# A change to a kernel

A Trainium2 kernel in Tile. Each change is traced through the code before it is run; then its result is given, and at the end why.

## The inputs

From the reference program:

~~~python
D_MODEL = 1024
BATCH = 1
SEQ = 1024
DEPTH = 1
ML_H = 4
ML_HD = D_MODEL // 8
ML_W = ML_H * ML_HD
ML_CONV = 4
ML_CHUNK = 64
ATT_H = 8
ATT_KV = 2
ATT_HD = 64
ATT_W = ATT_H * ATT_HD
WINDOW = 128
ATT_BLOCK = WINDOW
ROPE_THETA = 10000.0
MIX_W = ML_W + ATT_W
IN_COLS = 4 * ML_W + 2 * ML_H + ATT_W + 2 * ATT_KV * ATT_HD
D_FF = 2816
FFN_CONV = 3
N_MOD = 6
RMS_EPS = 1e-6
kernel_name = "hybrid_mlstm_swa_convffn_layer"
_drawn_inputs = setup_inputs
def setup_inputs(seed: int = 0) -> dict:
    key = jax.random.key(seed)
    ks = jax.random.split(key, 24)
    f32 = jnp.float32
    nrm = lambda k, shp, s: jax.random.normal(k, shp, f32) * s
    gain = lambda k, shp: 1.0 + 0.05 * jax.random.normal(k, shp, f32)
    L = DEPTH
    f_bias = jnp.linspace(3.0, 6.0, ML_H, dtype=f32)[None, :] + nrm(ks[7], (L, ML_H), 0.1)
    return {
        "x": nrm(ks[0], (BATCH, SEQ, D_MODEL), 1.0),
        "c": nrm(ks[1], (BATCH, D_MODEL), 1.0),
        "w_ada": nrm(ks[2], (L, D_MODEL, N_MOD * D_MODEL), 0.5 * D_MODEL ** -0.5),
        "b_ada": nrm(ks[3], (L, N_MOD * D_MODEL), 0.02),
        "pre_mix_g": gain(ks[4], (L, D_MODEL)),
        "w_in": nrm(ks[5], (L, D_MODEL, IN_COLS), D_MODEL ** -0.5),
        "ml_conv_w": nrm(ks[6], (L, ML_CONV, 2 * ML_W), ML_CONV ** -0.5),
        "ml_conv_b": nrm(ks[8], (L, 2 * ML_W), 0.02),
        "ml_i_b": nrm(ks[9], (L, ML_H), 0.1),
        "ml_f_b": f_bias,
        "ml_norm_g": gain(ks[10], (L, ML_H, ML_HD)),
        "attn_sinks": nrm(ks[11], (L, ATT_H), 1.0),
        "attn_norm_g": gain(ks[12], (L, ATT_W)),
        "w_out": nrm(ks[13], (L, MIX_W, D_MODEL), MIX_W ** -0.5),
        "post_mix_g": gain(ks[14], (L, D_MODEL)),
        "pre_ffn_g": gain(ks[15], (L, D_MODEL)),
        "w_up": nrm(ks[16], (L, D_MODEL, 2 * D_FF), D_MODEL ** -0.5),
        "ffn_conv_w": nrm(ks[17], (L, FFN_CONV, 2 * D_FF), FFN_CONV ** -0.5),
        "ffn_conv_b": nrm(ks[18], (L, 2 * D_FF), 0.02),
        "w_down": nrm(ks[19], (L, D_FF, D_MODEL), D_FF ** -0.5),
        "post_ffn_g": gain(ks[20], (L, D_MODEL)),
    }
def setup_inputs(seed=0):
    import zlib
    import numpy as np
    out = dict(_drawn_inputs(seed))
    spreads = {}
    factors = {'pre_mix_g': 3.941,
     'ml_conv_b': 64.0,
     'ml_i_b': 200.0,
     'ml_norm_g': 7.908,
     'attn_sinks': 22.9,
     'attn_norm_g': 4.366,
     'post_mix_g': 4.058,
     'pre_ffn_g': 2.942,
     'ffn_conv_b': 7.449,
     'post_ffn_g': 4.208}
    for name, (base, spread) in spreads.items():
        noise = np.random.default_rng([zlib.crc32(name.encode()), seed]).standard_normal(out[name].shape)
        drawn = base * np.exp(spread * noise) if base else spread * noise
        out[name] = __import__('jax').numpy.asarray(drawn.astype(out[name].dtype))
    for name, factor in factors.items():
        out[name] = (out[name] * factor).astype(out[name].dtype)
    return out
~~~

## The kernel

This version passes the check below. Parts that the changes do not touch are left out, as marked.

~~~python
import math
from contextlib import ExitStack
import numpy as np
import concourse.bass as bass
import concourse.tile as tile
from concourse import mybir
from concourse._compat import with_exitstack
F32 = mybir.dt.float32
F32R = mybir.dt.float32r
AF = mybir.ActivationFunctionType
ALU = mybir.AluOpType
AX = mybir.AxisListType
PSUM = bass.MemoryType.PSUM
DRAM = bass.MemoryType.DRAM
P = 128
D = 1024
S = 1024
NB = S // P
KD = D // P
# ... lines 20 to 24 left out
EPS = 1e-6
NEG = -1e30
C_BADA = 0
C_PREMIX = C_BADA + 48
C_PREFFN = C_PREMIX + 8
# ... lines 30 to 36 left out
NCOL = C_FCB + 2 * NFF
K_ID = 0
K_COS = K_ID + 128
K_SIN = K_COS + 256
NCONST = K_SIN + 256
VG = 264
VW = HD + 2
ATT0 = ML_H * VW
MIXC = ATT0 + 512
@with_exitstack
def layer_kernel(
# ... lines 48 to 56 stand in the diff
    w_up: bass.AP,
    w_down: bass.AP,
    cols: bass.AP,
    rows: bass.AP,
    consts: bass.AP,
    out: bass.AP,
    dbg=None,
):
    nc = tc.nc
    V, A, G, T = nc.vector, nc.scalar, nc.gpsimd, nc.tensor
    def f(ap):
        return ap.bitcast(F32)
    def bc(ap, axis, shape):
        return ap.unsqueeze(axis).to_broadcast(shape)
    def split(hi, lo, src, eng=V):
        return A.copy(hi, src), eng.tensor_tensor(lo, src, f(hi), op=ALU.subtract)
    def mm3(ps, lh, ll, rh, rl, first, last):
        T.matmul(ps, lh, rh, start=first, stop=False)
        T.matmul(ps, lh, rl, start=False, stop=False)
        return T.matmul(ps, ll, rh, start=False, stop=last)
    def rstd_of(dst, ssq, n):
        G.tensor_scalar(dst, ssq, 1.0 / n, EPS, op0=ALU.mult, op1=ALU.add)
        G.tensor_tensor(dst, dst, neghalf[:, : dst.shape[1]], op=ALU.pow)
    cp = ctx.enter_context(tc.tile_pool(name="const", bufs=1))
    drp = ctx.enter_context(tc.tile_pool(name="scratch", bufs=1, space=DRAM))
    ident = cp.tile([P, P], F32, name="ident")
    cv = cp.tile([P, NCOL], F32, name="cv")
    rw = cp.tile([P, 16], F32, name="rw")
    ones = cp.tile([P, P], F32, name="ones")
    neghalf = cp.tile([P, 8], F32, name="neghalf")
    mod = cp.tile([P, 48], F32, name="mod")
    gains = cp.tile([P, 4, 8], F32, name="gains")
    nsink = cp.tile([P, 8], F32, name="nsink")
    g_mix, g_ffn, p_mix, p_ffn = (gains[:, i, :] for i in range(4))
    g_dram = drp.tile([2, D], F32, name="g_dram")
    u_dram = drp.tile([2, 32, P], F32, name="u_dram")
    x1_dram = drp.tile([S, D], F32, name="x1_dram")
    hp = ctx.enter_context(tc.tile_pool(name="hT", bufs=1))
    mixp = ctx.enter_context(tc.tile_pool(name="mix", bufs=1))
    wp = ctx.enter_context(tc.tile_pool(name="w", bufs=1))
    px = ctx.enter_context(tc.tile_pool(name="psum_x", bufs=1, space=PSUM))
    adap = tc.alloc_tile_pool(name="ada", bufs=1, side="right")
    py = tc.alloc_tile_pool(name="psum_y", bufs=1, space=PSUM)
    mm = lambda name: px.tile([P, 512], F32, tag="mm", bufs=2, name=name)
    pB = lambda name: px.tile([P, 512], F32, tag="B", bufs=2, name=name)
    pA = lambda name: py.tile([P, 512], F32, tag="A", bufs=2, name=name)
    pC = lambda name: py.tile([P, 512], F32, tag="C", bufs=2, name=name)
    def block_tile(b, name):
        return mixp.tile([P, MIXC], F32, tag=f"mix{b}", name=name)
    def transposed_pair(i, name):
        return tuple(hp.tile([P, KD, 512], F32R, tag=f"{part}{i}", name=f"{name}{part}{i}") for part in ("hi", "lo"))
    def w_raw(name):
        return wp.tile([P, 4 * VG], F32, tag="raw", bufs=3, name=name)
    def w_pair(name):
        return tuple(wp.tile([P, 4 * VG], F32R, tag=part, bufs=3, name=f"{name}{part}") for part in ("hi", "lo"))
    rests = {}
    def w_unit(src, w, name, engs=(V,), dst=None):
        raw = w_raw(f"{name}raw")
        nc.sync.dma_start(raw[:, :w], src)
        hi, lo = (dst or w_pair)(name)
        n = w // len(engs)
        for i, eng in enumerate(engs):
            s = slice(i * n, (i + 1) * n)
            rests[name] = split(hi[:, s], lo[:, s], raw[:, s], eng)[1]
        return hi, lo
    cb = adap.tile([P, D], F32, name="cb")
    ubk = adap.tile([P, 4 + S], F32, name="ubk")
    yp = tc.alloc_tile_pool(name="first_qk", bufs=1, side="right")
# ... lines 125 to 133 stand in the diff
    def ada_sum(j, w):
        return V.scalar_tensor_tensor(w, w, 0.5, cb, op0=ALU.mult, op1=ALU.mult, accum_out=mod[:, j : j + 1])
    def behind(dma, mm_):
        tc.add_manual_dep(dma.ins, mm_.ins.name, mybir.DependencyInfo(mybir.DependencyClass.Sync, mybir.DependencyReason.DATA), reason="load in step")
    def order(later, earlier):
        tc.add_manual_dep(later.ins, earlier.ins.name, mybir.DependencyInfo(mybir.DependencyClass.NoSync, mybir.DependencyReason.DATA), reason="order")
    def mod_shift(part, k0, k1):
        s = slice(8 * part + k0, 8 * part + k1)
        V.tensor_tensor(mod[:, s], mod[:, s], cv[:, C_BADA + 8 * part + k0 : C_BADA + 8 * part + k1], op=ALU.add)
    def mod_gain(dst, part, base, k0, k1, plus):
        mod_shift(part, k0, k1)
        V.scalar_tensor_tensor(
            dst[:, k0:k1], mod[:, 8 * part + k0 : 8 * part + k1], plus,
            cv[:, base + k0 : base + k1], op0=ALU.add, op1=ALU.mult,
        )
    units = []
    NU = 22
    def ensure(n):
        while len(units) < min(n, NU):
            u = len(units)
            if u in (4, 5):
                units.append(w_unit(w_vg[u - 4], 4 * VG, f"w{u}"))
            else:
                units.append(w_unit(w_in[u if u < 4 else u - 2], 1024, f"w{u}"))
    front = tc.manual_schedule()
    front.__enter__()
    hT = [transposed_pair(i, "hT") for i in range(2)]
# ... lines 161 to 179 stand in the diff
            raw = w_raw(f"w{u}raw")
            units.append(w_pair(f"w{u}"))
            first.append((raw, *units[u]))
        c = slice(512 * i, 512 * (i + 1))
        nc.sync.dma_start(first[u][0][:, c], w_in[u][:, c])
    def first_split(u, i):
# ... lines 186 to 200 stand in the diff
    ada_pair(1)
    first_load(0, 1)
    first_load(1, 1)
# ... lines 204 to 295 stand in the diff
        if k and k + 3 < KD:
# ... lines 297 to 305 stand in the diff
        next(sums, None)
        if k == 0:
            for u in range(2):
                for do in first_split(u, 1):
                    do()
        ensure({1: 3, 3: 4}.get(k, 0))
    ada_left = list(range(16, 48))
    def ada_bg(pool, after=None):
        j = ada_left.pop(0)
        did = ada_sum(j, ada_load(j, pool.tile([P, D], F32, tag="w", bufs=2, name=f"ada{j}")))
# ... lines 316 to 318 left out
    def token_group(u, n, evac):
        (h0, l0), (h1, l1) = units[u], units[u + 1]
        uh = [h0[:, : 4 * n].rearrange("p (k n) -> p k n", k=4), h1[:, : 4 * n].rearrange("p (k n) -> p k n", k=4)]
        ul = [l0[:, : 4 * n].rearrange("p (k n) -> p k n", k=4), l1[:, : 4 * n].rearrange("p (k n) -> p k n", k=4)]
        pairs = [(b, h) for p in (0, NB - 2) for h in range(2) for b in (p, p + 1)]
        todo = pairs[:4] + [(b, h) for b in range(2, NB - 2) for h in range(2)] + pairs[4:]
        tiles = {}
        for b, h in todo:
            hi, lo = hT[b // 4]
            ts = slice((b % 4) * P, (b % 4 + 1) * P)
            if b not in tiles:
                tiles[b] = mm(f"tg{u}_{b}")
            ps = tiles[b]
            for k in range(4 * h, 4 * h + 4):
                ends[u, b] = mm3(ps[:, :n], hi[:, k, ts], lo[:, k, ts], uh[h][:, k % 4, :], ul[h][:, k % 4, :], k == 0, k == KD - 1)
            if h:
                evac(b, ps)
    pkv = [p(f"kv{i}") for i in range(2) for p in (pA, pC)]
    pv = [p(f"v{i}") for i in range(2) for p in (mm, pB)]
    def passes(k):
        if k == 0:
            return [(n, b) for t in range(2) for n in range(2) for b in range(4 * t, 4 * t + 4)]
        return [(n, b) for n in ((0, 1) if k < KD - 1 else (1, 0)) for b in range(NB)]
    for k in range(KD):
        h_chunk(k)
        for n, b in passes(k):
                hi, lo = hT[b // 4]
                ts = slice((b % 4) * P, (b % 4 + 1) * P)
                uh, ul = (part[:, (k % 4) * 256 : (k % 4 + 1) * 256] for part in units[2 * (k // 4) + n])
                ps = (pkv, pv)[n][b // 2][:, 256 * (b % 2) : 256 * (b % 2 + 1)]
                mm3(ps, hi[:, k, ts], lo[:, k, ts], uh, ul, k == 0 and b % 2 == 0, k == KD - 1 and b % 2 == 1)
    V.tensor_scalar(nsink, rw[:, 8:16], -1.0, None, op0=ALU.mult)
    front.__exit__(None, None, None)
    ap0.release()
    mix = [block_tile(b, f"mix{b}") for b in range(NB)]
    vscale = 0.25 / math.sqrt(HD)
    def mix_v(b):
        return mix[b][:, :ATT0].rearrange("p (h v) -> p h v", h=ML_H)
    def mix_chunk(b, k):
        return mix_v(b)[:, k, :HD] if k < ML_H else mix[b][:, ATT0 + (k - ML_H) * P : ATT0 + (k - ML_H + 1) * P]
    ap_ = tc.alloc_tile_pool(name="att", bufs=1, side="right")
    khi = ap_.tile([P, S], F32R, name="khi")
    klo = ap_.tile([P, S], F32R, name="klo")
    vat = ap_.tile([P, NB, 2, 65], F32, name="vat")
    G.memset(vat[:, :, :, 64:65], 1.0)
    trig = ap_.tile([P, 2, NB, 32], F32, name="trig")
# ... lines 365 to 367 left out
    def rope(dst, src, b, nh):
        cb_ = cos[:, b, :].unsqueeze(1).unsqueeze(1).to_broadcast([P, nh, 2, 32])
        sb_ = sin[:, b, :].unsqueeze(1).to_broadcast([P, nh, 32])
        ta = ap_.tile([P, 256], F32, tag="ra", bufs=2, name=f"ra{b}_{nh}")
        tb = ap_.tile([P, 256], F32, tag="rb", bufs=2, name=f"rb{b}_{nh}")
        ta = ta[:, : nh * 64].rearrange("p (h t f) -> p h t f", h=nh, t=2)
        tb = tb[:, : nh * 64].rearrange("p (h t f) -> p h t f", h=nh, t=2)
        V.tensor_tensor(ta, src, cb_, op=ALU.mult)
        V.tensor_tensor(tb[:, :, 0, :], src[:, :, 1, :], sb_, op=ALU.mult)
        V.tensor_tensor(tb[:, :, 1, :], src[:, :, 0, :], sb_, op=ALU.mult)
        G.tensor_tensor(dst[:, :, 0, :], ta[:, :, 0, :], tb[:, :, 0, :], op=ALU.subtract)
        G.tensor_tensor(dst[:, :, 1, :], ta[:, :, 1, :], tb[:, :, 1, :], op=ALU.add)
    krs = {}
    def k_turn(b):
        ps = pkv[b // 2][:, 256 * (b % 2) : 256 * (b % 2 + 1)]
# ... lines 383 to 385 left out
        A.copy(vat[:, b, :, :64], ps[:, P : 2 * P].rearrange("p (v d) -> p v d", v=2))
    def k_split(b):
        pk = pB(f"pk{b}")
        T.transpose(pk[:, :P], krs[b][:, :P], ident)
        ts = slice(b * P, (b + 1) * P)
        split(khi[:, ts], klo[:, ts], pk[:, :P])
    later = ap_.tile([P, P], F32, name="later")
    G.memset(later, 1.0)
    G.affine_select(later, later, pattern=[[1, P]], compare_op=ALU.is_ge, fill=0.0, base=-1, channel_multiplier=-1)
    rsta = cp.tile([P, NB], F32, name="rsta")
    marks = []
    def att_front(gi, b, ps):
        qr = ap_.tile([P, 256], F32, tag="qr", bufs=2, name=f"qr{gi}_{b}")
        rope(qr.rearrange("p (h t f) -> p h t f", h=4, t=2),
             ps[:, :256].rearrange("p (h t f) -> p h t f", h=4, t=2), b, 4)
        pq = pB(f"pq{gi}_{b}")
        for i in range(2):
            T.transpose(pq[:, i * P : (i + 1) * P], qr[:, i * P : (i + 1) * P], ident)
        qhi = ap_.tile([P, 256], F32R, tag="qhi", bufs=2, name=f"qhi{gi}_{b}")
        qlo = ap_.tile([P, 256], F32R, tag="qlo", bufs=2, name=f"qlo{gi}_{b}")
        A.activation(qhi, pq[:, :256], AF.Copy, scale=0.125)
        marks.append(V.scalar_tensor_tensor(qlo, pq[:, :256], 0.125, f(qhi), op0=ALU.mult, op1=ALU.subtract))
        ngm = ap_.tile([P, 4], F32, tag="ngm", bufs=3, name=f"ngm{gi}_{b}")
        mx = ap_.tile([P, 4], F32, tag="mx", bufs=3, name=f"mx{gi}_{b}")
        es = ap_.tile([P, 4], F32, tag="es", bufs=4, name=f"es{gi}_{b}")
        sinks = rw[:, 8:16].rearrange("p (v j) -> p j v", v=2)[:, 2 * gi : 2 * gi + 2, :]
        nsk = nsink.rearrange("p (v j) -> p j v", v=2)[:, 2 * gi : 2 * gi + 2, :]
        sm = ap_.tile([P, 4, P], F32, tag="sm", bufs=4, name=f"sm{gi}_{b}")
        kn = P if b == 0 else 2 * P
        ks = slice((b + 1) * P - kn, (b + 1) * P)
        pss = [pA(f"s{gi}_{b}_{v}")[:, : 2 * kn].rearrange("p (j k) -> p j k", j=2) for v in range(2)]
        for i in range(2):
            for n, (qt, kt) in enumerate(((qhi, khi), (qhi, klo), (qlo, khi))):
                for v in range(2):
                    r = slice(64 * v, 64 * v + 64)
                    T.matmul(pss[v][:, i, :], qt[r, i * P : (i + 1) * P], kt[r, ks], start=n == 0, stop=n == 2)
        smv = sm.rearrange("p (j v) k -> p v j k", v=2)
        for v in range(2):
            si = smv[:, v]
            if b == 0:
                A.copy(si, pss[v])
                G.affine_select(si, si, pattern=[[0, 2], [-1, P]], compare_op=ALU.is_ge, fill=NEG, base=0, channel_multiplier=1)
            else:
                A.copy(si, pss[v][:, :, P:])
                V.copy_predicated(si, bc(later.bitcast(mybir.dt.uint32), 1, [P, 2, P]), pss[v][:, :, :P])
        V.tensor_reduce(mx, sm, axis=AX.X, op=ALU.max)
        V.scalar_tensor_tensor(ngm.rearrange("p (j v) -> p j v", v=2), mx.rearrange("p (j v) -> p j v", v=2), -1.0, nsk, op0=ALU.mult, op1=ALU.min)
        for i in range(4):
            A.activation(sm[:, i, :], sm[:, i, :], AF.Exp, bias=ngm[:, i : i + 1])
# ... lines 435 to 437 left out
    def att_back(gi, b, sm, den):
        pt = pB(f"pt{gi}_{b}").rearrange("p (a b) -> p a b", a=4)
        for i in range(4):
            T.transpose(pt[:, i, :], sm[:, i, :], ident)
        pT = ap_.tile([P, 4, P], F32, tag="pT", bufs=4, name=f"pT{gi}_{b}")
        A.copy(pT, pt)
        pTs = [(pT, vat[:, max(b - 1, 0)])]
        if b:
            pN = ap_.tile([P, 4, P], F32, tag="pT", bufs=4, name=f"pN{gi}_{b}")
            G.affine_select(pN, pT, pattern=[[0, 4], [1, P]], compare_op=ALU.is_ge, fill=0.0, base=0, channel_multiplier=-1)
            G.affine_select(pT, pT, pattern=[[0, 4], [-1, P]], compare_op=ALU.is_ge, fill=0.0, base=-1, channel_multiplier=1)
# ... lines 449 to 461 left out
        if gi == 1:
            sq = ap_.tile([P, 4, P], F32, tag="sm", bufs=4, name=f"asq{b}")
# ... lines 464 to 511 left out
    R = 32
# ... lines 513 to 520 left out
    V.tensor_scalar(tB, tA, 2.0, None, op0=ALU.add)
    V.reciprocal(tB, tB)
    V.tensor_tensor(tA, tA, tB, op=ALU.mult)
    V.tensor_tensor(tB, tA, tA, op=ALU.mult)
# ... lines 525 to 527 left out
    V.scalar_tensor_tensor(tC, tC, 1.0, tA, op0=ALU.add, op1=ALU.mult)
    V.tensor_scalar(tA, gf_, 0.0, None, op0=ALU.min)
    V.scalar_tensor_tensor(tC, tC, -2.0, tA, op0=ALU.mult, op1=ALU.add)
    def gates_rows():
# ... lines 532 to 543 left out
        V.tensor_tensor(arow, irow, brow, op=ALU.subtract)
        V.tensor_tensor_scan(crow, arow, arow, NEG, op0=ALU.max, op1=ALU.max)
        t1 = cut(736, R)
        t2 = cut(768, R)
# ... lines 548 to 564 left out
        A.activation(erow, urow, AF.Exp, bias=mprev)
        for i, r in enumerate((urow, erow)):
            nc.sync.dma_start(u_dram[i], r)
        V.tensor_tensor(brow, urow, brow, op=ALU.subtract)
# ... lines 569 to 571 left out
        A.activation(wrow, arow, AF.Exp, bias=urow[:, P - 1 : P])
# ... lines 573 to 588 left out
    lp = tc.alloc_tile_pool(name="ml", bufs=1, side="right")
    def conv_chunk(u, ch, name):
        hi, lo = units[u]
        hi = hi[:, :1024].rearrange("p (k n) -> p k n", k=8)
        lo = lo[:, :1024].rearrange("p (k n) -> p k n", k=8)
        kind, h = name[0], ch % 4
        if kind == "q":
            ub = wp.tile([P, 4 + S], F32, tag="ub", bufs=1, name=f"ub{name}")
# ... lines 597 to 610 left out
        A.activation(z, y, AF.Tanh, scale=0.5)
        V.scalar_tensor_tensor(y, z, 1.0, y, op0=ALU.add, op1=ALU.mult)
        return y
    def ml_head(h, q, k):
        ub = lp.tile([P, 2, NB, P], F32, tag="U", bufs=2, name=f"U{h}")
# ... lines 616 to 623 left out
        for g in range(2):
# ... lines 625 to 634 left out
            for i in range(4):
                bs = slice((4 * g + i) * P, (4 * g + i + 1) * P)
                T.matmul(pS[:, i * P : (i + 1) * P], k[:, bs], q[:, bs], start=True, stop=True)
                T.transpose(pK[:, i * P : (i + 1) * P], k[:, bs], ident)
            sq = lp.tile([P, 4, P], F32, tag="sq", bufs=2, name=f"sq{h}_{g}")
# ... lines 640 to 706 left out
    def row_broadcast(i, name, after=None):
        t = wp.tile([P, 4 + S], F32, tag="ub", name=name)[:, :D]
# ... lines 709 to 717 left out
    for k in range(KD):
        raw = w_raw(f"woraw{k}")
        nc.sync.dma_start(raw[:, :D], w_out[k * P : (k + 1) * P, :])
        wo.append([op.tile([P, D], F32R, name=f"wo{part}{k}") for part in ("hi", "lo")])
        split(*wo[k], raw[:, :D], G if k % 2 == 0 else V)
    o_group(u + 2, 1)
    py = tc.alloc_tile_pool(name="psum_z", bufs=1, space=PSUM)
    pU = lambda name: py.tile([P, D], F32, tag="u", bufs=2, name=name)
    halves = [slice(512 * h, 512 * (h + 1)) for h in range(2)]
    ssb = cp.tile([P, 2, NB], F32, name="ssb")
    rsb = cp.tile([P, 2, NB], F32, name="rsb")
# ... lines 729 to 731 left out
    F = [hp.tile([P, KD, 512], F32, tag=tag, name=f"F{i}") for i, tag in enumerate(("hi1", "lo1"))]
    def mix_t(b):
        mhi, mlo = (t[:, :D].rearrange("p (a b) -> p a b", a=KD) for t in w_pair(f"mt{b}"))
        for h in range(2):
            ps = pB(f"mtp{b}_{h}")
            for i in range(4):
                k = 4 * h + i
                T.transpose(ps[:, i * P : (i + 1) * P], mix_chunk(b, k), ident)
            for i in range(4):
                k = 4 * h + i
                gc = cv[:, C_MIXG + k : C_MIXG + k + 1]
                A.activation(mhi[:, k, :], ps[:, i * P : (i + 1) * P], AF.Copy, scale=gc)
                V.scalar_tensor_tensor(mlo[:, k, :], ps[:, i * P : (i + 1) * P], gc, f(mhi[:, k, :]), op0=ALU.mult, op1=ALU.subtract)
# ... lines 745 to 751 left out
    def w_slot(n, name):
        if n < 2 * EARLY:
            tag = ("hi", "lo")[n % 2]
        elif n < 2 * EARLY + 5:
            tag = "hi"
        else:
# ... lines 758 to 762 left out
            tag = "hi"
        return wp.tile([P, 4 * VG], F32R, tag=tag, bufs=3, name=name)[:, :D].rearrange("p (a b) -> p a b", a=2)
    def up_raw(j, v, when=0):
        if (j, v, when) not in raws:
            raws[j, v, when] = w_raw(f"fu{j}_{v}_{when}")[:, :D]
            nc.sync.dma_start(raws[j, v, when], w_up[2 * j + v])
        return raws[j, v, when]
    def up_tees(j):
        if j not in tees:
            g, v = up_raw(j, 0), up_raw(j, 1)
            t12, t34 = (mixp.tile([P, MIXC], F32, tag=f"mix{3 + i}", name=f"T{j}_{i}") for i in range(2))
            t = [t12[:, :512], t12[:, 512:D], t34[:, :512], t34[:, 512:D]]
            b11, b21, b12, b22 = g[:, :512], g[:, 512:], v[:, :512], v[:, 512:]
            V.tensor_tensor(t[0], b12, b11, op=ALU.subtract)
            V.tensor_tensor(t[1], b22, t[0], op=ALU.subtract)
            V.tensor_tensor(t[2], b22, b12, op=ALU.subtract)
            V.tensor_tensor(t[3], b21, t[1], op=ALU.subtract)
            tees[j] = t
        return tees[j]
    def fensure(n):
        for at in range(len(wq), min(n, len(flat))):
# ... lines 784 to 793 left out
            w = w_slot(at, f"w{j}_{i}")
            splits.append(split(w[:, 0], w[:, 1], src))
            wq[j, i] = w
    def half_tiles(tag, name):
        t = mixp.tile([P, MIXC], F32, tag=tag, name=name)
        return t[:, :512], t[:, 512:D]
    PAIR = (("mix1", "mix2"), ("mix5", "mix6"), ("mix3", "mix4"), ("mix1", "mix2"))
    def pair_sums(b):
        ts = slice(b * P, (b + 1) * P)
        f11, f12, f21, f22 = F[0][:, :4, ts], F[0][:, 4:, ts], F[1][:, :4, ts], F[1][:, 4:, ts]
        s1, s2, s3, s4 = (t.rearrange("p (a b) -> p a b", a=4) for i in PAIR[b] for t in half_tiles(i, f"s{i}_{b}"))
        V.tensor_tensor(s1, f21, f22, op=ALU.add)
        V.tensor_tensor(s2, s1, f11, op=ALU.subtract)
        V.tensor_tensor(s3, f11, f21, op=ALU.subtract)
        V.tensor_tensor(s4, f12, s2, op=ALU.subtract)
        return s1, s2, s3, s4
    def rstd(dst, ssq):
        V.tensor_scalar(dst, ssq, 1.0 / D, EPS, op0=ALU.mult, op1=ALU.add)
        G.tensor_tensor(dst, dst, neghalf[:, :1], op=ALU.pow)
    sums = []
    mts = [mix_t(0)]
    for b in range(NB):
        if b + 1 < NB:
            mts.append(mix_t(b + 1))
        mhi, mlo = mts[b]
        if b >= NB - 3:
            fensure(2 * (b - NB + 4))
        xb = w_raw(f"xr{b}")[:, :D]
        nc.sync.dma_start(xb, x[b * P : (b + 1) * P, :])
        y = pU(f"y{b}")
        for cs in halves:
            for k in range(KD):
                mm3(y[:, cs], mhi[:, k, :], mlo[:, k, :], wo[k][0][:, cs], wo[k][1][:, cs], k == 0, k == KD - 1)
        m = 0 if b == 6 else b
        t = block_tile(m, f"t{b}")[:, :D]
        A.activation(t, y, AF.Square, accum_out=ssb[:, 0, b : b + 1])
        rstd(rsb[:, 0, b : b + 1], ssb[:, 0, b : b + 1])
        t = block_tile(m, f"ty{b}")[:, :D]
        V.scalar_tensor_tensor(t, y, rsb[:, 0, b : b + 1], g1b, op0=ALU.mult, op1=ALU.mult)
        V.tensor_tensor(xb, xb, t, op=ALU.add)
        nc.scalar.dma_start(x1_dram[b * P : (b + 1) * P, :], xb)
        t = block_tile(m, f"tq{b}")[:, :D]
        A.activation(t, xb, AF.Square, accum_out=ssb[:, 1, b : b + 1])
        rstd(rsb[:, 1, b : b + 1], ssb[:, 1, b : b + 1])
        t = block_tile(m, f"tn{b}")[:, :D]
        V.tensor_scalar(t, xb, rsb[:, 1, b : b + 1], None, op0=ALU.mult)
        ts = slice((b % 4) * P, (b % 4 + 1) * P)
        for h in range(2):
            ps = mm(f"ht{b}_{h}")
            th = t[:, 512 * h : 512 * (h + 1)]
            for i in range(4):
                T.transpose(ps[:, i * P : (i + 1) * P], th[:, i * P : (i + 1) * P], ident)
            for i in range(4):
                k = 4 * h + i
                e, src = F[b // 4][:, k, ts], ps[:, i * P : (i + 1) * P]
                if h == 0:
                    V.tensor_scalar(e, src, g_ffn[:, k : k + 1], mod[:, 24 + k : 25 + k], op0=ALU.mult, op1=ALU.add)
                else:
                    A.activation(e, src, AF.Identity, bias=mod[:, 24 + k : 25 + k], scale=g_ffn[:, k : k + 1])
            if b < 4:
                a = (A11, A12)[h]
                split(a[:, 0, :, ts], a[:, 1, :, ts], F[0][:, 4 * h : 4 * h + 4, ts])
# ... lines 856 to 861 stand in the diff
        ts = slice(b * P, (b + 1) * P)
        for s, dst in zip(sums[b], (S1, S2, S3, S4)):
            cast, rest = split(dst[:, 0, :, ts], dst[:, 1, :, ts], s)
            if b == 0:
                order(cast, splits[2 * EARLY - 1][0])
                order(rest, splits[2 * EARLY - 1][1])
    left = {1: A11, 2: A12, 3: S4, 5: S1, 6: S2, 7: S3}
    hist = []
    def up_product(ps, j, i, first, last):
        fensure(flat.index((j, i)) + 6)
        w, a = wq[j, i], left[i]
        for k in range(4):
            ks = slice(k * P, (k + 1) * P)
            st, en = first and k == 0, last and k == 3
            T.matmul(ps, w[:, 0, ks], a[:, 0, k, :], start=st, stop=False, skip_group_check=True)
            T.matmul(ps, w[:, 0, ks], a[:, 1, k, :], start=False, stop=False, skip_group_check=True)
            ends = T.matmul(ps, w[:, 1, ks], a[:, 0, k, :], start=False, stop=en, skip_group_check=True)
        hist.append(ends)
    def conv3(src, ch, t):
        w = lambda i: cv[:, C_FCW + 3 * ch + i : C_FCW + 3 * ch + i + 1]
        A.activation(t, src, AF.Identity, bias=cv[:, C_FCB + ch : C_FCB + ch + 1], scale=w(2))
        for tap in (1, 0):
            sh = 2 - tap
            V.scalar_tensor_tensor(t[:, sh:], src[:, : S - sh], w(tap), t[:, sh:], op0=ALU.mult, op1=ALU.add)
    NP = 11
    a_dram = drp.tile([7, NP, P, 512], F32, name="a_dram")
    PLANE = {1: 0, 7: 1, 2: 2, 4: 3, 5: 4, 6: 5, 3: 6}
    aT = {}
    def ff_tile(tag, name):
        pool, kw = (wp, dict(bufs=1)) if tag == "ub" else (wp, dict(bufs=3)) if tag == "lo" else (mixp, {})
        n = {"ub": 4 + S, "lo": 4 * VG}.get(tag, MIXC)
        return pool.tile([P, n], F32, tag=tag, name=name, **kw)[:, :D]
    gate_c = {}
    def up_early(j):
        ps = pB(f"e{j}")
        ug = ff_tile(("mix0", "ub", "lo", "lo")[j], f"ug{j}")
        up_product(ps, j, 1, True, True)
        A.copy(ug[:, 512:], ps)
        up_product(ps, j, 2, False, True)
# ... lines 901 to 907 stand in the diff
            ug = gate_c[j]
            T.matmul(px_, ident, ug[:, 512:], start=True, stop=True, skip_group_check=True)
        else:
            ug = ff_tile("mix0", f"ug{j}")
            pz = pB(f"Z{j}")
            up_product(px_, j, 1, True, True)
            A.copy(p1, px_)
            up_product(pz, j, 2, True, True)
            V.tensor_tensor(ug[:, :512], p1, pz, op=ALU.add)
        up_product(px_, j, 6, False, True)
        u2 = p1
        A.copy(u2, px_)
        up_product(py_, j, 5, True, True)
        A.copy(p5, py_)
        up_product(px_, j, 7, False, True)
        V.tensor_tensor(uv[:, 512:], p5, px_, op=ALU.add)
        up_product(py_, j, 3, False, True)
        V.tensor_tensor(uv[:, :512], u2, py_, op=ALU.add)
        up_product(px_, j, 4, False, True)
        A.copy(ug[:, 512:], px_)
        yv = ff_tile("mix5", f"yv{j}")
        yg = ff_tile("mix7" if j % 2 else ("mix6", "ub")[j // 2 % 2], f"yg{j}")
        conv3(uv, NFF + j, yv)
        conv3(ug, j, yg)
        A.activation(yg, yg, AF.Gelu_apprx_tanh)
        V.tensor_tensor(yg, yg, yv, op=ALU.mult)
        aT[j] = yg
        if j % 2:
# ... lines 936 to 938 left out
            tags = ("lo", "ub") if j == 1 else ("lo", "lo") if j < NFF - 1 else ("mix3", "mix4")
            s12, s4 = ff_tile(tags[0], f"s12_{r}"), ff_tile(tags[1], f"s4_{r}")[:, :512]
            V.tensor_tensor(s12[:, :512], a21, a22, op=ALU.add)
            V.tensor_tensor(a21, a11, a21, op=ALU.subtract)
            V.tensor_tensor(s12[:, 512:], s12[:, :512], a11, op=ALU.subtract)
            V.tensor_tensor(s4, a12, s12[:, 512:], op=ALU.subtract)
# ... lines 945 to 951 left out
    sums.append(pair_sums(3))
# ... lines 953 to 958 left out
    sp.release()
    dp = tc.alloc_tile_pool(name="down", bufs=1, side="right")
    STREAM = AHEAD = 5
    rb = {}
    HOME = {5: "hi0", 6: "hi0", 7: "lo0", 8: "lo0", 0: "hi1", 1: "hi1"}
    def resident(r):
        if r not in rb:
            if r in HOME:
                mates = [q for q in HOME if HOME[q] == HOME[r]]
                t = hp.tile([P, 2, 4, 512], F32, tag=HOME[r], name=f"rb{r}")
                rb.update({q: t[:, n] for n, q in enumerate(mates)})
            else:
                rb[r] = dp.tile([P, 4, 512], F32, name=f"rb{r}")
        return rb[r]
# ... lines 973 to 979 stand in the diff
        i = n % 10
        if i >= 6:
            return wslots["l"][:, i - 6]
        return wp.tile([P, 4 * VG], F32R, tag=("hi", "lo")[i % 2], bufs=3, name=name)[:, :D].rearrange("p (a b) -> p a b", a=2)
    def d_source(i, r):
        if i == 1:
            a = aT[NFF - 2][:, :512]
            if r < STREAM or r < NP - 1:
                t = w_raw(f"ra{i}_{r}")[:, :D]
# ... lines 989 to 992 left out
            return a, w
        if (i, r) not in araw:
            t = w_raw(f"ra{i}_{r}")[:, :D].rearrange("p (a c) -> p a c", a=2)
            n = min(2, NP - r)
            nc.sync.dma_start(t[:, :n], a_dram[PLANE[i], r : r + n].rearrange("a p c -> p a c"))
            for m in range(n):
                araw[i, r + m] = t[:, m]
        q = resident(r)
        if i == 2:
# ... lines 1002 to 1017 stand in the diff
            a, w = d_source(i, r)
            pair = []
            for part, src in (("A", a), ("B", w)):
                t = d_slot(f"{part}{i}_{r}")
                split(t[:, 0], t[:, 1], src)
                pair.append(t)
            uq[i, r] = pair
    def d_unit(ps, i, r, first, last, tbs):
        a, w = uq[i, r]
        for tb in tbs:
            ts = slice(tb * P, (tb + 1) * P)
            T.matmul(ps[tb], a[:, 0, ts], w[:, 0], start=first and r == 0, stop=False, skip_group_check=True)
            T.matmul(ps[tb], a[:, 0, ts], w[:, 1], start=False, stop=False, skip_group_check=True)
            ends = T.matmul(ps[tb], a[:, 1, ts], w[:, 0], start=False, stop=last and r == NP - 1, skip_group_check=True)
        hist.append(ends)
    def d_product(ps, i, first, n=NP):
        for r in range(n):
# ... lines 1035 to 1042 stand in the diff
    for tb in range(4):
        A.copy(sn[tb], X[tb])
    Z = d_banks("dz")
    d_product(Z, 2, True)
    y0 = [dp.tile([P, D], F32, name=f"y0_{tb}") for tb in range(4)]
    c22 = [dp.tile([P, 512], F32, name=f"c22_{tb}") for tb in range(4)]
# ... lines 1049 to 1061 stand in the diff
    for tb in range(4):
        V.tensor_tensor(c22[tb], s5[tb], X[tb], op=ALU.add)
        A.activation(s5[tb], c22[tb], AF.Square, accum_out=ssb[:, 1, 4 + tb : 5 + tb])
        V.tensor_scalar(ssb[:, 1, 4 + tb : 5 + tb], ssb[:, 1, 4 + tb : 5 + tb], D * EPS, None, op0=ALU.add)
        V.tensor_tensor(c22[tb], c22[tb], g2b[:, 512:], op=ALU.mult)
        x1s.append(ff_tile(f"mix{4 + tb}", f"x1_{tb}"))
        behind(nc.sync.dma_start(x1s[tb], x1_dram[tb * P : (tb + 1) * P, :]), hist[-1])
# ... lines 1069 to 1074 stand in the diff
        densure(units.index((4, r)) + 1)
    for tb in range(4):
        junk = ff_tile("mix0", f"junk{tb}")
        rs = rsb[:, 0, tb : tb + 1]
        A.activation(junk, y0[tb], AF.Square, accum_out=ssb[:, 0, tb : tb + 1])
        rstd_of(rs, ssb[:, 0, tb : tb + 1], D)
        V.tensor_tensor(y0[tb], y0[tb], g2b, op=ALU.mult)
        V.scalar_tensor_tensor(y0[tb], y0[tb], rs, x1s[tb], op0=ALU.mult, op1=ALU.add)
        nc.sync.dma_start(out[tb * P : (tb + 1) * P, :], y0[tb])
    x1s = []
# ... lines 1085 to 1095 stand in the diff
        V.tensor_scalar(rs, s2[:, 0:1], s2[:, 1:2], 1.0 / D, op0=ALU.add, op1=ALU.mult)
        G.tensor_tensor(rs, rs, neghalf[:, :1], op=ALU.pow)
        for h, src in enumerate((yg, c22[tb])):
# ... lines 1099 to 1105 stand in the diff
    half = 32
    inv = (10000.0 ** (-np.arange(half) / half)).astype(np.float32)
    ang = np.arange(S, dtype=np.float32)[:, None] * inv[None, :]
    for base, fn in ((K_COS, np.cos), (K_SIN, np.sin)):
        t = fn(ang.astype(np.float64)).astype(np.float32).reshape(NB, P, half)
        k[:, base : base + NB * half] = t.transpose(1, 0, 2).reshape(P, NB * half)
    return k
def _columns(v):
    return v.reshape(-1, P).T
def _layout(inputs):
    g = {n: np.asarray(a) for n, a in inputs.items()}
    w_in = g["w_in"][0]
    qk, vm, om, gt, qa, ka, va = np.split(w_in, [1024, 1536, 2048, 2056, 2568, 2696], axis=1)
    heads = [0, 4, 1, 5, 2, 6, 3, 7]
    qa = np.concatenate([qa[:, 64 * h : 64 * h + 64] for h in heads], axis=1)
    half_units = lambda w: w.reshape(2, 4, P, w.shape[1]).transpose(0, 2, 1, 3).reshape(2, P, -1)
    chunk_unit = lambda w: w.reshape(1, KD, P, w.shape[1]).transpose(0, 2, 1, 3).reshape(1, P, -1)
    w_vg = half_units(np.concatenate([vm[:, :256], gt], axis=1))
    pair = [half_units(np.concatenate([ka, va], axis=1)), half_units(vm[:, 256:])]
    parts = [w[i : i + 1] for i in range(2) for w in pair]
    parts += [half_units(qa[:, :256]), half_units(qa[:, 256:])]
    for h in range(ML_H):
        parts.append(chunk_unit(qk[:, 128 * h : 128 * h + 128]))
        parts.append(chunk_unit(qk[:, 512 + 128 * h : 512 + 128 * h + 128]))
    for p in range(2):
        parts.append(half_units(om[:, 256 * p : 256 * p + 256]))
    w_up = g["w_up"][0].reshape(KD, P, 2, NFF, P).transpose(3, 2, 1, 0, 4).reshape(2 * NFF, P, D)
    cv = np.concatenate(
        [
            _columns(g["b_ada"][0]),
            _columns(g["pre_mix_g"][0]),
            _columns(g["pre_ffn_g"][0]),
            _columns(g["post_mix_g"][0]),
            _columns(g["post_ffn_g"][0]),
            _columns(g["ml_norm_g"][0].reshape(-1)),
            _columns(g["attn_norm_g"][0]),
            g["ml_conv_w"][0].reshape(4, 8, P).transpose(2, 1, 0).reshape(P, 32),
            _columns(g["ml_conv_b"][0]),
            g["ffn_conv_w"][0].reshape(3, 2 * NFF, P).transpose(2, 1, 0).reshape(P, 6 * NFF),
            _columns(g["ffn_conv_b"][0]),
# ... lines 1146 to 1161 stand in the diff
        "w_up": w_up,
        "w_down": g["w_down"][0],
        "cols": cv,
        "rows": rows,
        "consts": _constants(),
    }
def kernel(**inputs):
    import concourse.bacc as _bacc
    from concourse.bass_utils import run_bass_kernel_spmd as _run
    nc = _bacc.Bacc("TRN2", target_bir_lowering=False, num_devices=1)
    arrays, args = {}, []
    for name, a in _layout(inputs).items():
        a = np.ascontiguousarray(a)
        arrays[f"in_{name}_dram"] = a
        args.append(nc.dram_tensor(f"in_{name}_dram", a.shape, mybir.dt.from_np(a.dtype), kind="ExternalInput").ap())
    args.append(nc.dram_tensor("out_dram", (S, D), F32, kind="ExternalOutput").ap())
# ... lines 1178 to 1180 left out
    return r.results[0]["out_dram"].reshape(1, S, D)
~~~

## The check

Each version is built for the chip and then run in the instruction-level simulator with its race detector on. The run must end, and the outputs must be finite and agree with the reference within bounds. A version can fail by a data race, a semaphore race, a deadlock, NaN or inf, wrong values, a read of memory that it has not written, or a refusal by the build. The simulator fills memory that was never written with NaN and refuses most reads of bytes that still belong to an earlier tile. Tile gives a tile its slot at its first write; tiles of one tag take their slots in the order in which the code first writes them, while other ready work may be reordered; a deadlock over slots is found when the kernel is built.

## Change 1, to the kernel above

~~~diff
--- before.py
+++ after.py
@@ -48,9 +48,9 @@
     ctx: ExitStack,
     tc: tile.TileContext,
     x: bass.AP,
+    xt: bass.AP,
     w_ada: bass.AP,
     c: bass.AP,
-    ccol: bass.AP,
     w_vg: bass.AP,
     w_in: bass.AP,
     w_out: bass.AP,
@@ -125,9 +125,10 @@
     ap0 = tc.alloc_tile_pool(name="start", bufs=1, side="right")
     xT = ap0.tile([P, KD, S], F32, name="xT")
     ch8, th8 = (ap0.tile([KD, P], F32, name=n) for n in ("ch8", "th8"))
-    cc8, tc8 = (ap0.tile([P, KD], F32, name=n) for n in ("cc8", "tc8"))
+    eps = ap0.tile([P, 1], F32, name="eps")
     V.memset(ones, 1.0)
     V.memset(neghalf, -0.5)
+    V.memset(eps, EPS)
     def ada_load(j, w):
         nc.sync.dma_start(w, w_ada[j * P : (j + 1) * P, :])
         return w
@@ -161,19 +162,20 @@
     ssq = cp.tile([P, NB], F32, name="ssq")
     rst = cp.tile([P, NB], F32, name="rst")
     gb = cp.tile([P, KD], F32, name="gb")
-    xs = [block_tile(b, f"x{b}")[:, :D] for b in range(NB)]
-    def x_load(b):
-        nc.sync.dma_start(xs[b], x[b * P : (b + 1) * P, :])
-    def ada_tile(i, j):
-        i = i if i < 10 else (i - 10) ^ 1
-        if i < 2:
+    sqs = [block_tile(i, f"sq{i}")[:, :D] for i in range(2)]
+    acc = block_tile(2, "acc")[:, :D]
+    rbc = block_tile(3, "rbc")[:, :D]
+    def x_load(k):
+        nc.sync.dma_start(xT[:, k, :], xt[k * P : (k + 1) * P, :])
+    def ada_tile(k, i, j):
+        if k % 4 == 0:
             return ap0.tile([P, D], F32, tag=f"w{i}", name=f"ada{j}")
-        return block_tile(i - 2, f"ada{j}")[:, :D]
+        return block_tile((4, 6, 0)[k % 4 - 1] + i, f"ada{j}")[:, :D]
     adas = {}
     def ada_pair(k, which=(0, 1)):
         for i in which:
             j = (8 + k, k)[i]
-            adas[j] = ada_load(j, ada_tile(2 * k + i, j))
+            adas[j] = ada_load(j, ada_tile(k, i, j))
     first = []
     def first_load(u, i):
         if len(first) <= u:
@@ -186,15 +188,12 @@
         raw, hi, lo = (t[:, 512 * i : 512 * (i + 1)] for t in first[u])
         return lambda: A.copy(hi, raw), lambda: V.tensor_tensor(lo, raw, f(hi), op=ALU.subtract)
     nc.scalar.dma_start(ch8, c.rearrange("o (k m) -> (o k) m", k=KD))
-    nc.scalar.dma_start(cc8, ccol)
     x_load(0)
     nc.sync.dma_start(ident, consts[:, K_ID : K_ID + P])
-    for b in range(1, 6):
-        x_load(b)
+    for k in range(1, KD):
+        x_load(k)
+    ada_pair(0, (0,))
     nc.sync.dma_start(cv, cols)
-    ada_pair(0, (0,))
-    x_load(6)
-    x_load(7)
     ada_pair(0, (1,))
     first_load(0, 0)
     first_load(1, 0)
@@ -204,92 +203,81 @@
     ada_pair(2)
     nc.sync.dma_start(rw, rows.to_broadcast([P, 16]))
     ada_pair(3)
-    def x_square(b):
-        A.activation(hT[1][1][:, 6:8, :], xs[b].rearrange("p (a b) -> p a b", a=2), AF.Square, accum_out=ssq[:, b : b + 1])
-        rstd_of(rst[:, b : b + 1], ssq[:, b : b + 1], D)
-    xps = {}
-    def x_turn(b):
-        V.tensor_scalar(xs[b], xs[b], rst[:, b : b + 1], None, op0=ALU.mult)
-        for h in range(2):
-            ps = xps[b, h] = (mm, pB)[h](f"xtp{b}")
-            for i in range(4):
-                T.transpose(ps[:, i * P : (i + 1) * P], xs[b][:, (4 * h + i) * P : (4 * h + i + 1) * P], ident)
-    def x_evac(b, h, copy):
-        copy(xT[:, 4 * h : 4 * h + 4, b * P : (b + 1) * P], xps[b, h].rearrange("p (a b) -> p a b", a=4))
     def shift_gain(k):
         c = slice(k, k + 1)
         V.tensor_tensor(mod[:, c], mod[:, c], cv[:, C_BADA + k : C_BADA + k + 1], op=ALU.add)
         V.scalar_tensor_tensor(g_mix[:, c], mod[:, 8 + k : 9 + k], cv[:, C_PREMIX + k : C_PREMIX + k + 1], gb[:, c], op0=ALU.mult, op1=ALU.add)
+    halves_ = [slice(512 * t, 512 * (t + 1)) for t in range(2)]
+    def h_scale(k, ts, r):
+        V.scalar_tensor_tensor(xT[:, k, ts], xT[:, k, ts], g_mix[:, k : k + 1], r, op0=ALU.mult, op1=ALU.mult)
     def h_part(k, t):
-        c = slice(k, k + 1)
-        hk = xT[:, k, 512 * t : 512 * (t + 1)]
+        hk = xT[:, k, halves_[t]]
         hi, lo = (part[:, k, :] for part in hT[t])
+        sh = mod[:, k : k + 1]
         return (
-            lambda: A.activation(hk, hk, AF.Identity, bias=mod[:, c], scale=g_mix[:, c]),
-            lambda: V.tensor_scalar(hk, hk, g_mix[:, c], mod[:, c], op0=ALU.mult, op1=ALU.add),
-            lambda: A.copy(hi, hk),
-            lambda: V.tensor_tensor(lo, hk, f(hi), op=ALU.subtract),
+            lambda: A.activation(hi, hk, AF.Identity, bias=sh),
+            lambda: V.scalar_tensor_tensor(lo, hk, sh, f(hi), op0=ALU.add, op1=ALU.subtract),
         )
-    C_, D_ = A.copy, V.tensor_copy
-    x_square(0)
+    def x_square(k, ts):
+        A.activation((acc if k == 0 else sqs[k % 2])[:, ts], xT[:, k, ts], AF.Square)
+    def x_add(k, ts):
+        V.tensor_tensor(acc[:, ts], acc[:, ts], sqs[k % 2][:, ts], op=ALU.add)
+    whole = slice(0, S)
+    x_square(0, whole)
     A.activation(th8, ch8, AF.Tanh, scale=0.5)
     V.scalar_tensor_tensor(ch8, th8, 1.0, ch8, op0=ALU.add, op1=ALU.mult)
-    A.activation(tc8, cc8, AF.Tanh, scale=0.5)
-    V.scalar_tensor_tensor(cc8, tc8, 1.0, cc8, op0=ALU.add, op1=ALU.mult)
-    V.tensor_scalar(cc8, cc8, 0.5, None, op0=ALU.mult)
-    x_turn(0)
-    x_square(1)
-    x_turn(1)
-    x_square(2)
-    x_evac(0, 1, D_)
-    mps = []
-    def ada_product(j):
-        if not mps:
-            mps.append(pA("mod0"))
-        for k in range(KD):
-            T.matmul(mps[0][:, j : j + 1], adas[j][:, k * P : (k + 1) * P], cc8[:, k : k + 1], start=k == 0, stop=k == KD - 1)
-    for b in range(2, NB):
-        x_turn(b)
-        if b + 1 < NB:
-            x_square(b + 1)
-        x_evac(b - 2, 0, C_)
-        x_evac(b - 1, 1, D_ if b < 6 else C_)
-        if b == 4:
-            V.scalar_tensor_tensor(gb, cv[:, C_BADA + 8 : C_BADA + 16], 1.0, cv[:, C_PREMIX : C_PREMIX + 8], op0=ALU.add, op1=ALU.mult)
-        if b == 4:
-            ada_product(8)
-        if b == 5:
-            ada_product(0)
-    x_evac(6, 0, C_)
     cbs = []
     for h in range(2):
-        cbs.append(pA(f"cb{h}"))
+        cbs.append((mm, pB)[h](f"cb{h}"))
         for i in range(4):
             k = 4 * h + i
             T.matmul(cbs[h][:, i * P : (i + 1) * P], ident[:KD, k : k + 1].to_broadcast([KD, P]), ch8, start=True, stop=True)
-    V.tensor_tensor(mod[:, 0:1], mps[0][:, 0:1], cv[:, C_BADA : C_BADA + 1], op=ALU.add)
-    V.scalar_tensor_tensor(g_mix[:, 0:1], mps[0][:, 8:9], cv[:, C_PREMIX : C_PREMIX + 1], gb[:, 0:1], op0=ALU.mult, op1=ALU.add)
-    h0, h1 = h_part(0, 0), h_part(0, 1)
-    w0, w1 = first_split(0, 0), first_split(1, 0)
-    h0[1]()
-    w0[0]()
-    h0[2]()
-    w0[1]()
-    h0[3]()
-    x_evac(7, 0, D_)
-    w1[0]()
-    w1[1]()
-    h1[1]()
-    h1[2]()
-    h1[3]()
-    x_evac(7, 1, C_)
+    x_square(1, whole)
+    x_add(1, whole)
+    x_square(2, whole)
+    x_add(2, whole)
     for h in range(2):
         A.copy(cb[:, 512 * h : 512 * (h + 1)], cbs[h])
+    for k in range(3, KD - 1):
+        x_square(k, whole)
+        x_add(k, whole)
+    k = KD - 1
+    pss = pA("ss")
+    for t in range(2):
+        x_square(k, halves_[t])
+    for t in range(2):
+        x_add(k, halves_[t])
+        for b in range(4 * t, 4 * t + 4):
+            T.matmul(pss[:, b : b + 1], acc[:, b * P : (b + 1) * P], ones[:, 0:1], start=True, stop=True)
+    for t in range(2):
+        bs = slice(4 * t, 4 * t + 4)
+        A.activation(rst[:, bs], pss[:, bs], AF.Identity, bias=eps, scale=1.0 / D)
+        G.tensor_tensor(rst[:, bs], rst[:, bs], neghalf[:, bs], op=ALU.pow)
+    rbs = [p("rb") for p in (mm, pB)]
+    for b in range(NB):
+        T.matmul(rbs[b // 4][:, b % 4 * P : (b % 4 + 1) * P], rst[:, b : b + 1].to_broadcast([P, P]), ident, start=True, stop=True)
+    V.scalar_tensor_tensor(gb, cv[:, C_BADA + 8 : C_BADA + 16], 1.0, cv[:, C_PREMIX : C_PREMIX + 8], op0=ALU.add, op1=ALU.mult)
     def ada_sums(k):
         for j in (8 + k, k):
             ada_sum(j, adas[j])
             yield
         shift_gain(k)
+    for _ in ada_sums(0):
+        pass
+    w0, w1 = first_split(0, 0), first_split(1, 0)
+    w0[0]()
+    h0, h1 = h_part(0, 0), h_part(0, 1)
+    h_scale(0, halves_[0], rbs[0])
+    h0[0]()
+    w0[1]()
+    h0[1]()
+    A.copy(rbc[:, :512], rbs[0])
+    w1[0]()
+    w1[1]()
+    h_scale(0, halves_[1], rbs[1])
+    h1[0]()
+    h1[1]()
+    A.copy(rbc[:, 512:], rbs[1])
     for _ in ada_sums(1):
         pass
     def h_chunk(k):
@@ -297,9 +285,9 @@
             ada_pair(k + 3)
         sums = ada_sums(k + 2) if k + 2 < KD else iter(())
         if k + 1 < KD:
+            h_scale(k + 1, whole, rbc)
             for t in range(2):
-                act, _, cast, rest = h_part(k + 1, t)
-                act()
+                cast, rest = h_part(k + 1, t)
                 cast()
                 next(sums, None)
                 rest()
@@ -856,6 +844,9 @@
         if 4 <= b < 7:
             sums.append(pair_sums(b - 4))
     op.release()
+    py.release()
+    pd = tc.alloc_tile_pool(name="psum_d", bufs=1, space=PSUM)
+    pD = lambda name: pd.tile([P, 512], F32, tag="d", bufs=4, name=name)
     sp = tc.alloc_tile_pool(name="sums", bufs=1, side="right")
     S1, S2, S3, S4 = (pair_tile(sp, f"S{i}", f"S{i}") for i in (1, 2, 3, 4))
     def pair_split(b):
@@ -901,7 +892,7 @@
         A.copy(ug[:, :512], ps)
         gate_c[j] = ug
     def up(j):
-        px_, py_ = mm(f"X{j}"), pU(f"Y{j}")[:, :512]
+        px_, py_ = mm(f"X{j}"), pD(f"Y{j}")
         uv = ff_tile("mix1", f"uv{j}")
         p1, p5 = half_tiles("mix2", f"q{j}")
         if j < EARLY:
@@ -973,7 +964,7 @@
     def w_quarter(dst, r, q):
         c = 2 * r + q // 2
         behind(nc.sync.dma_start(dst, w_down[c * P : (c + 1) * P, halves[q % 2]]), hist[-9 if len(uq) < 2 else -6 if len(uq) < AHEAD else -1])
-    units = [(i, r) for i in (1, 2, 5, 6, 7, 3, 4) for r in range(NP)]
+    units = [(i, r) for i in (1, 2, 6, 5, 7, 3, 4) for r in range(NP)]
     uq, araw = {}, {}
     def d_slot(name):
         n = len(uq) * 2 + (name[0] == "B")
@@ -1002,16 +993,23 @@
             if r < STREAM:
                 w_quarter(q[:, 0], r, 0)
             w_quarter(q[:, 2], r, 2)
-        elif i == 5:
             w_quarter(q[:, 1], r, 1)
             V.tensor_tensor(q[:, 0], q[:, 1], q[:, 0], op=ALU.subtract)
         elif i == 6:
             w_quarter(q[:, 3], r, 3)
-            V.tensor_tensor(q[:, 0], q[:, 3], q[:, 0], op=ALU.subtract)
+            if r % 2 == 0:
+                t2s[:] = half_tiles(f"mix{5 + r // 2 % 2}", f"t2_{r}")
+            t2 = t2s[r % 2]
+            V.tensor_tensor(t2, q[:, 3], q[:, 0], op=ALU.subtract)
+            return araw[i, r], t2
+        elif i == 5:
             V.tensor_tensor(q[:, 1], q[:, 3], q[:, 1], op=ALU.subtract)
+        elif i == 7:
+            V.tensor_tensor(q[:, 2], q[:, 2], q[:, 3], op=ALU.subtract)
         elif i == 3:
-            V.tensor_tensor(q[:, 2], q[:, 2], q[:, 0], op=ALU.subtract)
-        return araw[i, r], q[:, {1: 0, 2: 2, 5: 0, 6: 0, 7: 1, 3: 3, 4: 2}[i]]
+            V.tensor_tensor(q[:, 2], q[:, 2], q[:, 0], op=ALU.add)
+        return araw[i, r], q[:, {1: 0, 2: 2, 5: 0, 7: 1, 3: 3, 4: 2}[i]]
+    t2s = []
     def densure(n):
         for at in range(len(uq), min(n, len(units))):
             i, r = units[at]
@@ -1035,8 +1033,9 @@
             densure(units.index((i, r)) + AHEAD)
             d_unit(ps, i, r, first, True, range(4))
     def d_banks(name):
-        u = pU(f"{name}u")
-        return [mm(f"{name}0"), pB(f"{name}1"), u[:, :512], u[:, 512:]]
+        return [mm(f"{name}0"), pB(f"{name}1")] + [pD(f"{name}{i}") for i in (2, 3)]
+    in_order = tc.manual_schedule(engines={mybir.EngineType.DVE})
+    in_order.__enter__()
     X = d_banks("dx")
     d_product(X, 1, True)
     sn = [t for i in (0, 1) for t in half_tiles(f"mix{i}", f"p1_{i}")]
@@ -1049,13 +1048,13 @@
     for tb in range(4):
         V.tensor_tensor(y0[tb][:, :512], sn[tb], Z[tb], op=ALU.add)
     Y = Z
+    d_product(X, 6, False)
+    for tb in range(4):
+        A.copy(sn[tb], X[tb])
     d_product(Y, 5, True)
     s5 = [t for i in (2, 3) for t in half_tiles(f"mix{i}", f"p5_{i}")]
     for tb in range(4):
         A.copy(s5[tb], Y[tb])
-    d_product(X, 6, False)
-    for tb in range(4):
-        A.copy(sn[tb], X[tb])
     d_product(X, 7, False)
     g2b = row_broadcast(1, "g2b", hist[-40])
     x1s = []
@@ -1069,6 +1068,7 @@
     d_product(Y, 3, False)
     for tb in range(4):
         V.tensor_tensor(y0[tb][:, 512:], sn[tb], Y[tb], op=ALU.add)
+    in_order.__exit__(None, None, None)
     TAIL = 4
     d_product(X, 4, False, NP - TAIL)
     for r in range(NP - TAIL, NP):
@@ -1085,11 +1085,14 @@
     for tb in range(4):
         x1s.append(ff_tile(f"mix{4 + tb}", f"x1_{4 + tb}"))
         nc.sync.dma_start(x1s[tb], x1_dram[(4 + tb) * P : (5 + tb) * P, :])
-    for n, tb in enumerate((2, 0, 1, 3)):
+    last = tc.manual_schedule(engines={mybir.EngineType.PE})
+    with last:
+        for tb in range(4):
+            for r in range(NP - TAIL, NP):
+                d_unit(X, 4, r, False, True, [tb])
+    for tb in range(4):
         b = 4 + tb
-        for r in range(NP - TAIL, NP):
-            d_unit(X, 4, r, False, True, [tb])
-        yg, junk = half_tiles(f"mix{n}", f"fin{tb}")
+        yg, junk = half_tiles(f"mix{tb}", f"fin{tb}")
         s2, rs = ssb[:, :, b], rsb[:, 0, b : b + 1]
         A.activation(junk, X[tb], AF.Square, accum_out=ssb[:, 0, b : b + 1])
         V.tensor_tensor(yg, X[tb], g2b[:, :512], op=ALU.mult)
@@ -1099,7 +1102,7 @@
             V.scalar_tensor_tensor(src, src, rs, x1s[tb][:, halves[h]], op0=ALU.mult, op1=ALU.add)
             (nc.sync, nc.scalar)[h].dma_start(out[b * P : (b + 1) * P, halves[h]], src)
     dp.release()
-    py.release()
+    pd.release()
 def _constants():
     k = np.zeros((P, NCONST), np.float32)
     k[:, K_ID : K_ID + P] = np.eye(P, dtype=np.float32)
@@ -1146,16 +1149,12 @@
         ],
         axis=1,
     )
-    w_ada = np.ascontiguousarray(g["w_ada"][0].T)
-    for j in (0, 8):
-        b = slice(j * P, (j + 1) * P)
-        w_ada[b] = g["w_ada"][0][:, b].reshape(KD, P, P).transpose(1, 0, 2).reshape(P, D)
     rows = np.concatenate([g["ml_i_b"][0], g["ml_f_b"][0], g["attn_sinks"][0]])[None, :]
     return {
         "x": g["x"].reshape(S, D),
-        "w_ada": w_ada,
+        "xt": g["x"].reshape(S, D).T,
+        "w_ada": g["w_ada"][0].T,
         "c": g["c"].reshape(1, D),
-        "ccol": _columns(g["c"]),
         "w_vg": w_vg,
         "w_in": np.concatenate(parts, axis=0),
         "w_out": g["w_out"][0],
~~~

### Trace

1. Hunks in order.
- Signature: `xt` added, `ccol` removed.
- `cc8`, `tc8` replaced by `eps` [128,1], memset.
- `xs` replaced by `sqs` (mix0, mix1), `acc` (mix2), `rbc` (mix3); `x_load` fills `xT[:, k, :]`; `ada_tile` remapped.
- Load order: eight x chunks, ada 8, `cv`, ada 0.
- Front rewritten: squares into `acc`, PSUM `cb0` (mm), `cb1` (B), `pss` (A), `rbs` (mm, B); `h_scale`, two-step `h_part`.
- `h_chunk` calls `h_scale(k + 1, whole, rbc)`.
- `py.release()` early; pool `pd`, tag "d", bufs 4.
- `up` takes `pD`.
- `units` order 1,2,6,5,7,3,4; `d_source` rewritten, `t2` on mix5/mix6.
- `d_banks` on `pD`; DVE `in_order` block; products 6 and 5 swapped; block exit.
- Tail: PE `last` block; `pd.release()`.
- Layout: plain `w_ada.T`, `xt`.

2. Do the mix tags of the front cycle? `ada_tile`: k=0,4 use w0/w1; k=1,5 mix4/5; k=2,6 mix6/7; k=3,7 mix0/1. Pair 3 takes the slots of `sqs`, whose last readers are `x_add(6)` and `x_add(7, halves_[1])`; its load follows every x load on the sync queue, so those readers can finish. Pair k+3 is loaded in `h_chunk(k)`; its slot's previous pair k-1 was summed earlier (pairs 0, 1 before the loop, pair 2 in `h_chunk(0)`, pair 3 in `h_chunk(1)`). `rbc` on mix3 collides with none.

3. Front PSUM. mm: cb0 slot 0, rb slot 1, `pv[0]` slot 0 (freed by the `cb` copy), `pv[2]` slot 1 (freed by `A.copy(rbc[:, :512], rbs[0])`). B likewise. A: `pss`, kv0, then kv1 reusing the slot of `pss` after the Identity activations. All of these readers stand before the `passes` matmuls. `pss` columns 0..7 and `rbs` blocks are single matmuls with `start=True`; the Trainium skill, "PSUM — Partial Sum Buffer", says that clears bits, not data, so earlier columns survive.

4. Front values. `acc[:, bP:(b+1)P].T @ ones` gives the sum of squares per token, in fp32. `rst = pss/D + eps`, then pow with `neghalf[:, 4:8]`, inside [128, 8]. The broadcast matmul gives out[m, n] = rst[n, b], the token's factor on every partition. `h_scale` writes x·g·r in place, after the squares read `xT`; hi = hk + sh, lo = (hk + sh) − hi. `mod[:, k]` and `g_mix[:, k+1]` are written first: pairs 0, 1 explicitly; in `h_chunk` the third `next(sums, None)` runs `shift_gain(k+2)`. Each DVE op has at most one PSUM tensor input. Blocks 0 and 8 of `w_ada` now pass through `ada_sum`, matching the plain transpose.

5. PSUM space. `px` holds mm 2 + B 2 banks. `psum_z` (2 × 2 banks) is released after the last `pU(f"y{b}")`, `pd` takes 4: total 8. `dx` takes mm, B, d, d; `dz` the other mm, B, d, d. All eight are live together and fit; the older `Y{j}` tiles have finished readers in `up`.

6. Down-projection algebra, with B11..B22 = q0..q3. Product 1 uses B11. For i=2, q0 = B12 − B11 = T1 and q2 = B21 is returned. i=6: t2 = B22 − T1 = T2. i=5: returns q0 = T1, sets q1 = B22 − B12 = T3. i=7: returns q1, sets q2 = B21 − B22. i=3: returns q3, sets q2 = B21 − B22 + T1 = B21 − T2, the old value for product 4. Is B11 overwritten too early? Unit (2, r) lies 11 positions after (1, r), and AHEAD is 5, so the split of (1, r) is already emitted. For r ≥ STREAM the load of q0 is in lines left out. X: P1, +P6 (copied to `sn`), +P7, +P4; Y: P5, +P3, as before. `Y = Z` restarts with `start=True` after the y0 adds read Z. The sums agree.

7. `t2` slots. r=0,1 mix5; 2,3 mix6; 4,5 mix5; 6,7 mix6; 8,9 mix5; 10 mix6. Each half is written, then read by its split at once; the next tile of the tag follows. For r=10 the second half is neither written nor read. Units indices: (6, 0) is 22; it is emitted when index + 5 ≥ 23, at (2, 7). Later `x1s` on mix5/6 come after (6, 10).

8. Do older tiles of mix5 and mix6 still have readers after that point? `yv21` on mix5 ends inside `up(21)`. mix6 last holds `yg20` (j=20: 10 % 2 = 0), which is `aT[NFF - 2]`. `d_source` reads `aT[NFF - 2][:, :512]` for i=1; for r=10 it is split at index 10, before `t2_2` at index 24. That reader is done. Other `yg20` readers (the two `s12` ops, `a21 = a11 − a21` and the plane stores) are issued in `up(21)`; the stores are in lines left out. For i ≠ 1 the printed code reads `a_dram`, not `aT`. No printed reader of mix6 trails `t2_2`.

9. Can the DVE fixed order deadlock? Inside `in_order`, DVE runs in program order. A split for unit n+4 precedes the matmuls of unit n. `d_slot` cycles 10 slots, two per unit: five units. Unit n+4 reuses the slots of unit n−1, whose matmuls are issued earlier. The `behind` edges point to `hist` entries already issued. The y0 adds wait on product 2 matmuls, whose splits precede them. `sn` copy after product 6 overwrites `sn` after the adds read it. `s5` on mix2/3 as before. `w_raw` for `araw` has 3 slots: a tile covers r, r+1 and is read by ScalarE and DVE splits in order. Every wait points backward in program order, so no cycle appears among printed lines. The `w_slot` lines for `wslots` are left out.

10. Block exit and tail. `d_product(X, 4, False, 7)` ensures up to index(4, 6) + 5 = 72 + 5 = 77 units, all of them. Units 73..76 stay resident; 76 reuses the slots of 71, already multiplied. The `last` block runs tb 0..3 × r 7..10, reading the four resident units. X banks are now four separate tiles, so evacuating X[0] cannot share a bank with PE writing X[1]. `fin{tb}` takes mix0..3: `junk3`, `sn`, `s5` readers are earlier. The loop now runs tb in 0..3 with b = 4 + tb, indices unchanged.

11. Order of pools: `op.release()`, then `py.release()`; `pd` is allocated above `px` and released last. The two `tc.manual_schedule(engines=...)` blocks, one for DVE and one for PE, are new.

12. Forecast. No printed line leads to a race, an unwritten read or a wrong sum. The possible faults are a slot deadlock under the fixed DVE order, then a builder refusal of the broadcast stationary operand or the `engines` blocks; neither follows from a printed line. The riskiest new access is the write of `t2_2` into mix6, which held `yg20`; it is closed by `a = aT[NFF - 2][:, :512]` being consumed at unit index 10, fourteen units earlier. The version is expected to pass.

Verdict before the run: it passes the check (chance of passing: 66 in 100).

### Result

The version deadlocked.

~~~text
DeadlockException: Deadlock detected!
Tile ubq1_3072 (needed by I-3073, InstMemset from kernel.py::587) is waiting for a slot of tag 'ub' of pool 'w' (bufs=1); all of that tag's slots are held by ubq0_2785.
Tile mix2_718 (needed by I-762, InstMemset from kernel.py::474) is waiting for a slot of tag 'mix2' (without tag= or offset=, a tile's tag is its name) of pool 'mix' (bufs=1); all of that tag's slots are held by acc_115.
Tile sq1_114 (needed by I-168, InstActivation from kernel.py::222) is waiting for a slot of tag 'mix1' of pool 'mix' (bufs=1); all of that tag's slots are held by ada3_153.
Tile ada12_299 (needed by I-300, InstDMACopy from kernel.py::133) is waiting for a slot of tag 'w0' of pool 'start' (bufs=1); all of that tag's slots are held by ada8_127.
If the tiles on a line above must be live at the same time, raise bufs= for their tag or give some of them another tag.
  line 1177, in kernel: with tile.TileContext(nc, schedule_with_timeline_sim=True) as tc:
~~~

## Trying a fix

The root is the line for `sq1_114`: the `x_square` activation I-168 waits for 'mix1', held by `ada3_153`. Slots go by first write, not by the `block_tile` call. The change maps pair 3 to mix0 and mix1, and `ada_pair(3)` writes `ada11` and `ada3` by DMA before any `x_square` writes `sqs`. `ada3` is freed only by `ada_sums(3)` in `h_chunk(1)`, behind all the squares in fixed order. `sq0` in mix0 meets `ada11` likewise. The lines for `ada12_299` (w0, held by `ada8_127`) and `mix2_718` (held by `acc_115`) follow, since their holders' readers stand behind the squares; `ubq1_3072` likely too. Both loads of pair 3 must follow every use of `sqs`. Placing them after the last `x_add` cures both tags and keeps the tag map.

~~~diff
--- before.py
+++ after.py
@@ -203,5 +203,4 @@
     ada_pair(2)
     nc.sync.dma_start(rw, rows.to_broadcast([P, 16]))
-    ada_pair(3)
     def shift_gain(k):
         c = slice(k, k + 1)
@@ -254,4 +253,5 @@
         A.activation(rst[:, bs], pss[:, bs], AF.Identity, bias=eps, scale=1.0 / D)
         G.tensor_tensor(rst[:, bs], rst[:, bs], neghalf[:, bs], op=ALU.pow)
+    ada_pair(3)
     rbs = [p("rb") for p in (mm, pB)]
     for b in range(NB):
~~~

`sq1` and `sq0` now take mix1 and mix0 first, and pair 3 waits only for squares and adds whose x loads stand earlier on the sync queue. Its sums come in `h_chunk(1)`, before pair 7 reuses the tags in `h_chunk(4)`. No tile or byte is added. The remaining risk is a later fault the early deadlock hid, in the DVE order block, the `t2` tiles or the new PSUM pool; the printed lines there count out. Chance of passing: 77 in 100.

The patched version passed the check.

The run confirms that pair 3's place set off the deadlock and that nothing hid behind it; the patched version was not run on a chip. The patch cures the fault and keeps the tag map. "must follow every use of `sqs`" is too strong: by the first-write rule, following the first writes of `sq1` and `sq0` gives the slot order. Letting `h_chunk(0)` load the pair, by dropping `k and`, is another place, untested.

## Why change 1 failed

The rule comes from the check's description: a tile gets its slot at its first write, and tiles of one tag are first written in code order.

In the kernel before the change, pair 3 went to mix4 and mix5, and every `x_load` wrote its `xs` tile before `ada_pair(3)`, so the earlier holders came first in both tags.

On a chip. The build stops while the instructions are being ordered, so no program exists and nothing reaches a chip.

The trace in hindsight. Step 2 went wrong: "its load follows every x load on the sync queue, so those readers can finish." It assumed that `sqs` held mix0 and mix1 from the `block_tile` call and that pair 3 came second. But `x_load` now fills `xT`, not a mix tile, and the context line `ada_pair(3)` is printed above the squares. Listing the first writes of mix1 in code order would have shown the pair's tile in front of the square's. Step 1 listed the loads only up to "ada 0" and dropped that line.

Step 12 inherited the error and placed the deadlock risk in the fixed DVE order. The patched version keeps that block, the broadcast operand and the `engines` calls unchanged, and it passed. The counts of steps 7, 8 and 10 hold on recount.

To carry over. When a change remaps tiles onto shared one-slot tags or changes which instruction first writes them, list each tag's tiles by the code position of their first write, unchanged context lines included. Then check that each tile's last reader does not depend on the next tile's first write or, in a fixed order, stand behind it.
